# A change to a kernel

A Trainium2 kernel in Tile. Each change is traced through the code before it is run; then its result is given, and at the end why.

## The inputs

From the reference program:

~~~python
D_MODEL = 1024
BATCH = 1
SEQ = 1024
DEPTH = 1
GRID_W = 64
CTX_LEN = 256
NA_HEADS = 8
NA_DH = 64
NA_W = NA_HEADS * NA_DH
NA_KH = 8
NA_KW = 16
GDN_HEADS = 4
GDN_DK = 128
GDN_DV = 128
GDN_W = GDN_HEADS * GDN_DV
GDN_QKV_W = 2 * GDN_HEADS * GDN_DK + GDN_W
GDN_CHUNK = 64
CONV_K = 5
ROPE_AXIS_DIM = GDN_DK // 2
ROPE_BASE = 10000.0
EPS = 1e-6
MIX_W = NA_W + GDN_W
IN_WIDTHS = (NA_W, NA_W, NA_W, NA_W, GDN_QKV_W, GDN_W, 2 * GDN_HEADS, 2 * GDN_HEADS)
IN_DIM = sum(IN_WIDTHS)
IN_SPLITS = tuple(int(s) for s in np.cumsum(IN_WIDTHS)[:-1])
kernel_name = 'hybrid_natten_gdn_diffusion_block'
_drawn_inputs = setup_inputs
def setup_inputs(seed: int = 0) -> dict:
    key = jax.random.key(seed)
    ks = jax.random.split(key, 16)
    f32 = jnp.float32
    nrm = lambda kk, shape, s: jax.random.normal(kk, shape, f32) * s
    x = nrm(ks[0], (BATCH, SEQ, D_MODEL), 1.0)
    c = nrm(ks[1], (BATCH, D_MODEL), 1.0)
    ctx = nrm(ks[2], (BATCH, CTX_LEN, D_MODEL), 1.0)
    c_ctx = nrm(ks[3], (D_MODEL,), 1.0)
    w_ada = nrm(ks[4], (DEPTH, D_MODEL, 3 * D_MODEL), 0.5 * D_MODEL ** -0.5)
    b_ada = nrm(ks[5], (DEPTH, 3 * D_MODEL), 0.01)
    g_pre = 1.0 + nrm(ks[6], (DEPTH, D_MODEL), 0.02)
    g_post = 1.0 + nrm(ks[7], (DEPTH, D_MODEL), 0.02)
    w_in = nrm(ks[8], (DEPTH, D_MODEL, IN_DIM), D_MODEL ** -0.5)
    conv_w = nrm(ks[9], (DEPTH, CONV_K, GDN_QKV_W), CONV_K ** -0.5)
    rpb = nrm(ks[10], (DEPTH, NA_HEADS, 2 * NA_KH - 1, 2 * NA_KW - 1), 0.1)
    A_log = jnp.log(jax.random.uniform(ks[11], (DEPTH, 2, GDN_HEADS), f32, 1.0, 16.0))
    dt = jnp.exp(jax.random.uniform(ks[12], (DEPTH, 2, GDN_HEADS), f32,
                                    math.log(1e-3), math.log(1e-1)))
    dt_bias = dt + jnp.log(-jnp.expm1(-dt))
    gdn_norm_w = 1.0 + nrm(ks[13], (DEPTH, GDN_DV), 0.02)
    w_out = nrm(ks[14], (DEPTH, MIX_W, D_MODEL), MIX_W ** -0.5)
    return {'x': x, 'c': c, 'ctx': ctx, 'c_ctx': c_ctx, 'w_ada': w_ada, 'b_ada': b_ada,
            'g_pre': g_pre, 'g_post': g_post, 'w_in': w_in, 'conv_w': conv_w, 'rpb': rpb,
            'A_log': A_log, 'dt_bias': dt_bias, 'gdn_norm_w': gdn_norm_w, 'w_out': w_out}
def setup_inputs(seed=0):
    import zlib
    import numpy as np
    out = dict(_drawn_inputs(seed))
    spreads = {}
    factors = {'b_ada': 4.821, 'g_pre': 6.551, 'g_post': 8.0, 'rpb': 8.0, 'gdn_norm_w': 8.0}
    for name, (base, spread) in spreads.items():
        noise = np.random.default_rng([zlib.crc32(name.encode()), seed]).standard_normal(out[name].shape)
        drawn = base * np.exp(spread * noise) if base else spread * noise
        out[name] = jnp.asarray(drawn.astype(out[name].dtype))
    for name, factor in factors.items():
        out[name] = (out[name] * factor).astype(out[name].dtype)
    return out
~~~

## The kernel

This version passes the check below. Parts that the changes do not touch are left out, as marked.

~~~python
import math
from contextlib import ExitStack
import ml_dtypes
import numpy as np
import concourse.bass as bass
import concourse.tile as tile
from concourse import mybir
from concourse._compat import with_exitstack
F32 = mybir.dt.float32
F32R = mybir.dt.float32r
I32 = mybir.dt.int32
AF = mybir.ActivationFunctionType
ALU = mybir.AluOpType
AX = mybir.AxisListType
PSUM = bass.MemoryType.PSUM
DRAM = bass.MemoryType.DRAM
P = 128
D = 1024
S = 1024
CT = 256
KC = 8
EPS = 1e-6
NEG = -1.0e30
NCOLS = (24, 32, 32, 24)
KCOL0 = (0, 8, 24, 40)
GCOL0 = (8, 0, 0, 0)
CTYPE = (0, 1, 1, 2)
GW = 497
RPB_FRONT = 136
RPB_LEN = 136 + 3720 + 136
SKEW = RPB_LEN + 240
# ... lines 32 to 70 left out
MOFF = {}
# ... lines 72 to 76 left out
MTOT = _o
W_PARTS = ([((1288, 248), (4096, 16)), ((0, P), (512, P)), ((1024, 264),)]
           + [((c, P),) for c in [1536] + [P * j + o for j in range(1, 4) for o in (0, 512, 1536)]
              + [2048 + P * j for j in range(12)] + [3584 + P * j for j in range(4)]])
W_OFF = {}
# ... lines 82 to 85 left out
def by_partition(w):
    return w.reshape(KC, P, -1).transpose(1, 0, 2)
# ... lines 88 to 111 left out
def bc(ap, shape):
    return ap.to_broadcast(shape)
MERGES = "0l 0t 1l 0z 0u 1t 0w 2l 0e 1z 1u 2t 1w 3l 1e 2z 2u 3t 2w 2e 3z 3u 3w 3e"
W_ORDER = [0, 3, 1, 2, 4, 5, 6, 7]
class K:
    def __init__(self, tc, I, out, dbg=None):
        self.tc, self.nc, self.I, self.out = tc, tc.nc, I, out
        self.dbg = dbg or {}
        self.na_first = None
        self.gm = {}
        self.gate = self.last_pe = self.last_hh = None
        self.seq = False
    def order(self, r, before):
        self.tc.add_manual_dep(r.ins, before, mybir.DependencyInfo(mybir.DependencyClass.NoSync,
                               mybir.DependencyReason.DATA), reason="order on a queue")
    def mm(self, *a, **k):
        r = self.nc.tensor.matmul(*a, **k)
        if self.seq:
            self.pe(r)
    def load(self, dst, src, gate=None):
        r = self.nc.sync.dma_start(dst, src)
        self.last_load = r.ins.name
        gate = gate or self.gate
        if gate:
            self.order(r, gate)
    def dump(self, name, ap):
        if name in self.dbg:
            self.nc.sync.dma_start(self.dbg[name], ap)
    def rsqrt(self, pool, x, n, tag, eps):
        y = pool.tile([P, n], F32, name=f"rq_y_{tag}", tag=f"rq_y{n}")
        self.nc.gpsimd.tensor_scalar(y, x, eps, None, ALU.add)
        self.nc.gpsimd.tensor_tensor(y, y, bc(self.mhalf, [P, n]), ALU.pow)
        return y
    def setup(self, ctx):
        tc, nc, I = self.tc, self.nc, self.I
        self.cp = ctx.enter_context(tc.tile_pool(name="cp", bufs=1, side="left"))
        self.dp = ctx.enter_context(tc.tile_pool(name="dp", bufs=1, space=DRAM))
        cp = self.cp
        c128 = cp.tile([P, 3 * P + 2], F32, name="c128")
# ... lines 151 to 155 left out
        self.cols = cp.tile([P, 117], F32, name="cols")
        self.gg_dram = self.dp.tile([1, D], F32, name="gg_dram")
        self.nwh = cp.tile([P, 1], F32, name="nwh")
        self.ones = cp.tile([P, 1], F32, name="ones")
        nc.gpsimd.memset(self.ones, 1.0)
        self.mhalf = cp.tile([P, 1], F32, name="mhalf")
        nc.gpsimd.memset(self.mhalf, -0.5)
    def phase0(self):
        tc, nc, I = self.tc, self.nc, self.I
        cp = self.cp
        self.hh = self.hp.tile([P, KC, S], F32R, name="hh")
        self.hl = self.hp.tile([P, KC, S], F32R, name="hl")
        self.chh = self.hp.tile([P, KC, CT], F32R, name="chh")
        self.chl = self.hp.tile([P, KC, CT], F32R, name="chl")
        np_, vp, ps = self.np, self.vp, self.ps
        self.v_dram = self.dp.tile([4, 64, 4, 512], F32, name="v_dram")
        self.gates = np_.tile([P, 10, 16], F32, name="gates")
        self.vcx = np_.tile([P, 2, 512], F32, name="vcx")
        with tc.tile_pool(name="p0", bufs=1, side="right", reuse_waits="tile") as p0:
            vt = p0.tile([P, P], F32, name="vt")
            nc.sync.dma_start(vt[:117], I["vecs"])
            pv = ps.tile([P, 512], F32, name="pv", tag="ta", bufs=3)
# ... lines 178 to 181 left out
            th = p0.tile([P, 16], F32, name="th")
            sc = self.sc = self.np.tile([P, 8, 32], F32, name="sc")
# ... lines 184 to 188 left out
            ss = p0.tile([P, 4], F32, name="ss")
            raw = p0.tile([P, KC, 512], F32, name="raw")
            xt = {}
            g0, g1 = [2, 3, 4, 5], [6, 7, 8, 9]
            def chain(dst, src):
                self.load(dst, src)
                self.gate = self.last_load
            def load_x(t):
                x = p0.tile([P, D], F32, name=f"x{t}", tag="x", bufs=4)
                chain(x, I["x"][(t - 2) * P:(t - 1) * P, :])
                sq = p0.tile([P, D], F32, name=f"sq{t}", tag="sq", bufs=1)
                nc.scalar.activation(sq, x, AF.Square, accum_out=ss[:, t - 2:t - 1])
                xt[t] = x
            def norms(ts, rb, ss):
                n = len(ts)
                r = self.rsqrt(p0, ss, n, f"x{ts[0]}", D * EPS)
                rr = p0.tile([P, D], F32, name=f"rr{ts[0]}", tag="sq", bufs=1).rearrange("p (a b) -> p a b", b=P)
                nc.vector.tensor_scalar(rr[:, :n, :], bc(r[:, :n].unsqueeze(2), [P, n, P]), float(D) ** 0.5, None, ALU.mult)
                pt = ps.tile([P, 512], F32, name=f"prr{ts[0]}", tag="tb", bufs=2)
                for i in range(n):
                    nc.tensor.transpose(pt[:, i * P:(i + 1) * P], rr[:, i, :], self.ident)
                nc.scalar.copy(rb, pt[:, :n * P])
            def turn(t, k):
                tag, bufs = (("ta", 3), ("pj", 3))[k > 0]
                pt = ps.tile([P, 4, P], F32, name=f"pt{t}_{k}", tag=tag, bufs=bufs)
                for i in range(4):
                    nc.tensor.transpose(pt[:, i, :], xt[t][:, (k + i) * P:(k + i + 1) * P], self.ident)
                return pt
            def modulate(rw, hi, lo, k, w, rb, alt=True):
                m = hi.shape[-1]
                a, b = am[:, k, w:w + 1], ab[k // 2][:, 0, k % 2, w:w + 1]
                nc.vector.scalar_tensor_tensor(rw, rw, a, rb[:, :m], ALU.mult, ALU.mult)
                if k % 2 and alt:
                    nc.scalar.activation(rw, rw, AF.Identity, bias=b)
                    nc.scalar.copy(hi, rw)
                    nc.gpsimd.tensor_tensor(lo, rw, hi.bitcast(F32), ALU.subtract)
                else:
                    self.last_hh = nc.scalar.activation(hi, rw, AF.Identity, bias=b).ins.name
                    nc.vector.scalar_tensor_tensor(lo, rw, b, hi.bitcast(F32), ALU.add, ALU.subtract)
# ... lines 228 to 231 left out
            rbt = lambda nm: p0.tile([P, 512], F32, name=f"rb{nm}", tag="rb", bufs=2)
            rb = rbt("a")
            am = p0.tile([P, 8, 2], F32, name="am")
            ab = []
            wt = {c: p0.tile([P, KC, 2 * P], F32R, name=f"wqk_{c}") for c in "hl"}
            wv = ([], [])
            wqk = [tuple([w[:, k, P * i:P * i + P] for k in range(KC)] for w in wt.values()) for i in range(2)]
            at = lambda nm, tag, b: ps.tile([P, 512], F32, name=nm, tag=tag, bufs=b)
            pvs = {t: at(f"pv{t}_1", "pj" if t < 5 else "ta", 3) for t in g0}
            pqk = [at(f"p{c}0_0", "ta", 3) for c in "qk"]
            def ada(q):
                par = at(f"par{q}", "tb", 2)
                for k2 in range(0, KC, 2):
                    wa = p0.tile([P, 2, 2, 256], F32, name=f"wada{q}{k2}", tag="wada", bufs=7)
# ... lines 246 to 259 left out
                rows = p0.tile([P, 512], F32, name=f"rows{q}", tag="rows", bufs=1)
# ... lines 261 to 267 left out
                abh = p0.tile([P, 2, 2, 2], F32, name=f"ab{q}")
# ... lines 269 to 276 left out
            def products(q):
                ks = range(2 * q, 2 * q + 2)
                for t in g0:
                    self.mm_tok(pvs[t][:, :264], wv, 0, 264, self.nat_tok(t - 2), ks)
                    if t % 2:
                        yield
                for i in range(2):
                    self.mm_qk(pqk[i], wqk[i], i, 0, ks)
            def load_rows(src, nm, ss, tag, bufs):
                for i in range(src.shape[0] // P):
                    x = p0.tile([P, D], F32, name=f"xr{nm}{i}", tag=tag, bufs=bufs)
                    chain(x, src[i * P:i * P + P, :])
                    self.order(nc.scalar.activation(x, x, AF.Square, accum_out=ss[:, i:i + 1]), self.last_hh)
            def load_t(src, nm, tag, bufs, kk):
                r = []
                for k in range(0, KC, kk):
                    w = p0.tile([P, kk, D // kk], F32, name=f"xt{nm}{k}", tag=tag, bufs=bufs)
                    chain(w, src[:, k:k + kk, :])
                    r.extend(w[:, j, :] for j in range(kk))
                return r
            def gate_w(c0):
                w = [p0.tile([P, KC, P], F32, name=f"wg{c0}{c}", tag="wada", bufs=7).bitcast(F32R) for c in "hl"]
                for k in (0, 4):
                    self.load_w(self.wp, c0, P, f"gz{c0}{k}", load=chain, ks=range(k, k + 4), dst=[v[:, k:k + 4, :] for v in w])
                return [[v[:, k, :] for k in range(KC)] for v in w]
# ... lines 302 to 310 left out
            ss1, ssc = (p0.tile([P, n], F32, name=f"ss{n}_") for n in (4, 2))
# ... lines 312 to 352 left out
        self.g_dram = self.dp.tile([P, SKEW], F32, name="g_dram")
# ... lines 354 to 358 left out
    def res_gate(self, cv, ps, q):
        nc, I = self.nc, self.I
        n = 256 * q
        st = lambda nm: self.wp.tile([P, 512], F32, name=nm, tag="st", bufs=4)
        par = ps.tile([P, 512], F32, name=f"parg{q}", tag="ta", bufs=3)[:, :256]
# ... lines 364 to 372 left out
        rows = cv.tile([P, 256], F32, name=f"growg{q}", tag="grow", bufs=1)
# ... lines 374 to 378 left out
        pg = ps.tile([P, 512], F32, name=f"pg{q}", tag="ta", bufs=3)
# ... lines 380 to 383 left out
    def load_w(self, pool, c0, n, tag, bufs=(3, 4, 4), halves=2, load=None, ks=None, dst=None):
# ... lines 385 to 387 left out
        for k0 in [ks[0]] if ks else range(0, KC, kk):
            wt = lambda c, dt, nb: pool.tile([P, 528], dt, name=f"w{c}_{tag}_{k0}", tag=f"w{c}", bufs=nb)[
# ... lines 390 to 403 left out
    def mm_chan(self, ps, w, hh, hl, t0, n, perm=False, ks=range(KC)):
        nc = self.nc
        his, los = w
        for k in ks:
            wh, wl = his[k], los[k]
            xh, xl = hh[:, k, t0:t0 + n], hl[:, k, t0:t0 + n]
            if perm:
                xh, xl = (v.rearrange("p (a t c) -> p t a c", a=8, t=4) for v in (xh, xl))
            self.mm(ps, wh, xh, start=(k == 0), stop=False)
            self.mm(ps, wh, xl, start=False, stop=False)
            self.mm(ps, wl, xh, start=False, stop=(k == KC - 1))
    def mm_tok(self, ps, w, c0, n, xsel, ks=range(KC)):
        nc = self.nc
        his, los = w
        for k in ks:
            wh, wl = his[k][:, c0:c0 + n], los[k][:, c0:c0 + n]
            xh, xl = xsel(k)
            self.mm(ps, xh, wh, start=(k == 0), stop=False)
            self.mm(ps, xl, wh, start=False, stop=False)
            self.mm(ps, xh, wl, start=False, stop=(k == KC - 1))
    def nat_tok(self, t):
        return lambda k: (self.hh[:, k, t * P:(t + 1) * P], self.hl[:, k, t * P:(t + 1) * P])
    def ctx_tok(self, t):
        return lambda k: (self.chh[:, k, t * P:(t + 1) * P], self.chl[:, k, t * P:(t + 1) * P])
    def values(self, pool, w, n, tiles):
        for t in tiles:
            sel = self.nat_tok(t - 2) if t >= 2 else self.ctx_tok(t)
            pv = self.ps.tile([P, 512], F32, name=f"pv{t}_{n}", tag="pj", bufs=3)
            self.mm_tok(pv[:, :264], w, 0, 264, sel)
            self.values_out(t, n, pv)
    def values_out(self, t, n, pv):
        nc = self.nc
        m = 264 if n == 0 else 248
        if t >= 2:
            vt = self.wp.tile([P, 512], F32, name=f"vt{t}_{n}", tag="st", bufs=4)
# ... lines 439 to 446 left out
    def mm_qk(self, ps, w, i, gr, ks=range(KC)):
        if gr == 2:
            self.mm_chan(ps[:, :CT], w, self.chh, self.chl, 0, CT, ks=ks)
        elif i:
            self.mm_chan(ps, w, self.hh, self.hl, 512 * gr, 512, ks=ks)
        else:
            self.mm_chan(ps.rearrange("p (t a c) -> p t a c", t=4, a=8), w, self.hh, self.hl, 512 * gr, 512, perm=True,
                         ks=ks)
    def qk_out(self, p, i, gr, src):
# ... lines 456 to 458 left out
        hi, lo = (self.wp.tile([P, 512], F32R, name=f"s{c}_{'qk'[i]}{p}{gr}", tag="st", bufs=4)[:, :n] for c in "hl")
# ... lines 460 to 467 left out
    def na_proj(self, ap, ps, pairs):
        for p in pairs:
            for i in range(2):
                w = self.load_w(self.wp, 512 * i + P * p, P, f"n{'qk'[i]}{p}")
                for gr in (2, 0, 1)[1 - i:]:
                    pq = ps.tile([P, 512], F32, name=f"p{'qk'[i]}{p}_{gr}", tag="pj", bufs=3)
                    self.mm_qk(pq, w, i, gr)
                    self.qk_out(p, i, gr, pq)
                    yield
            yield from self.gate_proj(ap, ps, p, 1536 + P * p)
    def gate_proj(self, ap, ps, j, c0, w=None):
        nc = self.nc
        w = w or self.load_w(self.wp, c0, P, f"gz{j}")
        for gr in range(2):
            pz = ps.tile([P, 512], F32, name=f"pz{j}_{gr}", tag="pj", bufs=3)
            self.mm_chan(pz, w, self.hh, self.hl, 512 * gr, 512)
            z = self.wp.tile([P, 512], F32, name=f"st_z{j}{gr}", tag="st", bufs=4)
            nc.scalar.activation(z, pz, AF.Tanh, scale=0.5)
            nc.vector.scalar_tensor_tensor(z, z, 1.0, pz, ALU.add, ALU.mult)
            nc.sync.dma_start(self.z_dram[P * j:P * j + P, 512 * gr:512 * gr + 512], z)
            yield
    def na_load(self, na, p):
# ... lines 490 to 493 left out
        for hh in range(2):
            r0 = P * p + 64 * hh
            kk = na.tile([P, S + CT], F32, name=f"kk{p}_{hh}", tag=f"kk{hh}")
# ... lines 497 to 499 left out
            for i, c in enumerate("hl"):
                q = na.tile([P, S], F32, name=f"q{c}{p}_{hh}", tag=f"q{c}{hh}")
# ... lines 502 to 507 left out
        for hh in range(2):
            gt = na.tile([P, GW], F32, name=f"gt{p}_{hh}", tag=f"gt{hh}")
# ... lines 510 to 512 left out
        vv = na.tile([P, 2 * S], F32, name=f"vv{p}", tag="vv").rearrange("p (t n d) -> p t n d", t=4, n=4)
# ... lines 514 to 518 left out
    def pe(self, r):
        if self.last_pe:
            self.order(r, self.last_pe)
        self.last_pe = r.ins.name
    def na_attn(self, na, ps):
        nc = self.nc
        def load(p):
            qk, gts, vv = self.na_pairs.pop(p) if p in self.na_pairs else self.na_load(na, p)
            self.na_first = self.na_first or self.last_load
            self.na_last = self.last_load
            return qk, gts, vv
        def load_z(p, rt):
            zs[p, rt] = na.tile([P, 512], F32, name=f"zs{p}_{rt}", tag=f"zs{rt}", bufs=1)
            self.load(zs[p, rt], self.z_dram[P * p:P * p + P, 512 * rt:512 * rt + 512])
        self.gms, self.gmi = [self.nw.tile([P, 640], F32, name=f"gm{i}") for i in range(3)], 0
# ... lines 534 to 541 left out
        def values(j):
            p, rt, ct = units[j]
            if ct == 0:
                po[p, rt] = ps.tile([P, 4, P], F32, name=f"po{p}_{rt}", tag="po", bufs=1)
# ... lines 546 to 549 left out
            rs = self.nw.tile([P, 8], F32, name=f"rs{p}_{rt}", tag="rs", bufs=2)
            nc.vector.tensor_scalar(rs, sums[p, rt].rearrange("p a b -> p (a b)"), 2.0, None, ALU.mult)
            nc.vector.reciprocal(rs, rs)
            rb[j] = self.nw.tile([P, 640], F32, name=f"rb{p}_{rt}", tag="pt", bufs=3)[:, :512].rearrange(
                "p (a b) -> p a b", a=8)
            nc.gpsimd.tensor_copy(rb[j], bc(rs.unsqueeze(2), [P, 8, 64]))
        def end(j):
            p, rt, _ = units[j]
            pt = ps.tile([P, 512], F32, name=f"prt{p}_{rt}", tag="po", bufs=1)
# ... lines 559 to 569 left out
            if p == 2:
                self.clock += 4
                w = [self.pf.tile([P, n], F32, name=f"early_{t}", tag=t)[:, :D]
# ... lines 573 to 578 left out
        for i in range(2 * len(units) + 3):
            if i < 2 * len(units):
                j, hh = divmod(i, 2)
                p, rt, ct = units[j]
                if (ct, hh) == (0, 0):
                    sums[p, rt] = self.nw.tile([P, 4, 2], F32, name=f"sums{p}_{rt}", tag="sums", bufs=2)
# ... lines 585 to 598 left out
    def split_w(self, k, hi, lo):
        self.wo[k] = (hi.bitcast(F32R), lo.bitcast(F32R))
        self.split_later(self.I["w_out"][k * P:(k + 1) * P, :], hi, lo)
    def split_later(self, src, hi, lo):
        self.pieces.extend((src[:, o:o + 512], hi[:, o:o + 512], lo[:, o:o + 512]) for o in (0, 512))
        self.load_pieces()
    def load_pieces(self):
        while self.pieces and len(self.staged) < 2:
            src, hi, lo = self.pieces.pop(0)
            self.nraw += 1
            raw = self.g3.tile([P, 512], F32, name=f"raw{self.nraw}", tag="wor", bufs=2)
            self.load(raw, src, self.na_last)
            self.staged.append((self.clock, raw, hi, lo))
    def split_piece(self, n=1, wait=0):
        nc = self.nc
        self.clock += 1
        for _ in range(n):
            if not self.staged or self.clock - self.staged[0][0] < wait:
                return
            _, raw, hi, lo = self.staged.pop(0)
            self.order(nc.scalar.copy(hi.bitcast(F32R), raw), self.last_exp)
            nc.gpsimd.tensor_tensor(lo.bitcast(F32R), raw, hi, ALU.subtract)
            self.load_pieces()
    def split_m(self, k, z, o=0):
        nc = self.nc
        if k not in self.ms:
            if k == 3:
                w = self.g3.tile([P, 18, P], F32, name=f"m{k}", tag="kq", bufs=2).rearrange("p t c -> p (t c)")
                w = w[:, :D], w[:, D:2 * D]
            else:
                w = [self.g3.tile([P, 10, P], F32, name=f"m{c}{k}", tag="kt", bufs=2).rearrange("p t c -> p (t c)")[:, :D]
# ... lines 630 to 634 left out
    def na_scores(self, ps, p, rt, ct, hh, pair, sums):
# ... lines 636 to 650 left out
        sc = ps.tile([P, 1024], F32, name=f"sc{p}_{u}_{hh}", tag="sc", bufs=1)
# ... lines 652 to 659 left out
        nm = self.nw.tile([P, 1], F32, name=f"nm{p}_{u}_{hh}", tag="nm", bufs=4)
        pt = self.nw.tile([P, 640], F32, name=f"pt{p}_{u}_{hh}", tag="pt", bufs=3)
# ... lines 662 to 665 left out
    def na_turn(self, ps, nm, m, pt):
        nc = self.nc
        pc = ps.tile([P, 256], F32, name=f"tc{nm}", tag="tc", bufs=1)
        pl = ps.tile([P, 384], F32, name=f"tr{nm}", tag="tr", bufs=1)
        for cc in range(2):
            self.pe(nc.tensor.transpose(pc[:, cc * P:(cc + 1) * P], pt[:, 384 + cc * P:384 + (cc + 1) * P], self.ident))
        tcx = self.nw.tile([P, 2, P], F32, name=f"tcx{nm}", tag="tcx", bufs=3)
# ... lines 673 to 676 left out
        tl = self.nw.tile([P, 384], F32, name=f"tl{nm}", tag="tl", bufs=3)
        nc.scalar.copy(tl[:m, :], pl[:m, :])
        return tl, tcx
    def na_values(self, p, rt, ct, vv, turned, po):
        nc = self.nc
        m = 4 * NCOLS[ct]
        for cc in range(2):
            for hh in (1, 0):
                hb = 64 * hh
                self.pe(nc.tensor.matmul(po[hb:hb + 64, ct, :], self.vcx[:, cc, P * p + hb:P * p + hb + 64],
                                         turned[hh][1][:, cc, :], start=(cc == 0), stop=False, tile_position=(0, hb)))
        for rc in range(3):
            for hh in (1, 0):
                hb = 64 * hh
                self.pe(nc.tensor.matmul(po[hb:hb + 64, ct, :], vv[:m, ct, rt + rc, hb:hb + 64],
                                         turned[hh][0][:m, rc * P:(rc + 1) * P],
                                         start=False, stop=(rc == 2), tile_position=(0, hb)))
    def phase2(self):
        tc, nc, I = self.tc, self.nc, self.I
        ps = self.ps
        with tc.tile_pool(name="cv", bufs=1, side="right", reuse_waits="tile") as cv:
            self.yd = {}
            rope = cv.tile([P, 1536], F32, name="rope")
            nc.sync.dma_start(rope, I["rope"])
            self.ssq = self.cp.tile([P, 4, 8], F32, name="ssq")
            self.fill, self.ready = self.projections(cv), []
            kq, conv, toks = {}, {}, {}
            def step(h, c):
                if c in "QKV":
                    i = "QKV".index(c)
                    conv[c] = self.conv(cv, ps, 4 * i + h, f"{'qkv'[i]}{h}", i > 0)
                elif c == "p":
                    next(self.fill)
                elif c == "G":
                    self.gate_prep(cv, ps)
                elif c == "F":
                    self.delta_front(cv, ps, h, kq[h])
                elif c == "R":
                    self.res_gate(cv, ps, h)
                elif c == "T":
                    toks[h] = self.qk_tok(cv, ps, h, conv["Q"], conv["K"], rope)
                elif c == "B":
                    kq[h] = self.qk_back(cv, ps, h, toks[h])
                else:
                    for t0 in (0, 2, 6):
                        n = 2 if t0 == 0 else 4
                        pt = ps.tile([P, 4, P], F32, name=f"vtp{h}_{t0}", tag="tb", bufs=2)
                        for t in range(t0, t0 + n):
                            nc.tensor.transpose(pt[:, t - t0, :], conv["V"][:, self.col(t):self.col(t) + P], self.ident)
                        vs = self.wp.tile([P, 512], F32, name=f"vs{h}_{t0}", tag="st", bufs=4).rearrange("p (t c) -> p t c", t=4)
                        nc.scalar.activation(vs[:, :n, :], pt[:, :n, :], AF.Copy, scale=0.5)
                        nc.sync.dma_start(self.vt_dram[h][:, t0:t0 + n, :], vs[:, :n, :])
            blocks = iter(())
            for h in range(4):
                for c in "QK":
                    step(h, c)
                    next(blocks, None)
                for _ in blocks:
                    pass
                step(h - 1, "F") if h else step(h, "G")
                if h > 1:
                    blocks = self.inv_groups((h - 2,), lambda nm, n: cv.tile([P, n], F32, name=nm, tag=nm[:2]))
                for c in "RVppTppUB":
                    step(h, c)
                    next(blocks, None)
            step(3, "F")
            for _ in blocks:
                pass
    def projections(self, pool):
        for h in range(1, 4):
            yield from self.gate_proj(pool, self.ps, 4 + h, 3584 + P * h)
        yield from self.na_proj(pool, self.ps, [1])
        w = self.load_w(self.wp, [(1024, 264)], 264, "nv0", halves=4)
        for t in range(2, 12, 2):
            self.values(pool, w, 0, [t % 10, t % 10 + 1])
            yield
        self.ready.append(True)
        yield from self.na_proj(pool, self.ps, [2, 3])
    def conv(self, cv, ps, chunk, tag, has_ctx):
        nc = self.nc
        w = self.load_w(self.wp, 2048 + P * chunk, P, f"g{tag}")
        xp = cv.tile([P, 1286], F32, name=f"xp_{tag}", tag="xp", bufs=2)
        acc = cv.tile([P, 1282], F32, name=f"acc_{tag}", tag="acc", bufs=3)
        s0 = 0 if has_ctx else 258
        if has_ctx:
            nc.gpsimd.memset(xp[:, 0:2], 0.0)
        nc.gpsimd.memset(xp[:, 258:260], 0.0)
        nc.gpsimd.memset(xp[:, 1284:1286], 0.0)
        if has_ctx:
            pc = ps.tile([P, 512], F32, name=f"gpc_{tag}", tag="pj", bufs=3)
            self.mm_chan(pc[:, :CT], w, self.chh, self.chl, 0, CT)
            nc.scalar.copy(xp[:, 2:258], pc[:, :CT])
        for gr in range(2):
            pl = ps.tile([P, 512], F32, name=f"gpl_{tag}{gr}", tag="pj", bufs=3)
            self.mm_chan(pl, w, self.hh, self.hl, 512 * gr, 512)
            nc.scalar.copy(xp[:, 260 + 512 * gr:772 + 512 * gr], pl)
        wc = lambda tap: self.cols[:, 48 + 12 * tap + chunk:49 + 12 * tap + chunk]
        av = acc[:, s0:]
        nc.scalar.activation(av, xp[:, s0 + 2:1284], AF.Copy, scale=wc(2))
        for tap in (0, 1, 3, 4):
            nc.vector.scalar_tensor_tensor(av, xp[:, s0 + tap:s0 + tap + 1282 - s0], wc(tap), av, ALU.mult, ALU.add)
        nc.scalar.activation(xp[:, s0:1282], av, AF.Tanh, scale=0.5)
        nc.vector.scalar_tensor_tensor(av, xp[:, s0:1282], 1.0, av, ALU.add, ALU.mult)
        return acc
    @staticmethod
    def col(t):
        return t * P if t < 2 else t * P + 2
    def qk_tok(self, cv, ps, h, qa, ka, rope):
        nc, col = self.nc, self.col
        toks = []
        for which, acc in ((1, qa), (0, ka)):
            groups = ((2, 4), (6, 4)) if which else ((0, 2), (2, 4), (6, 4))
            first, m = groups[0][0], 10 - 2 * which
            ss = self.ssq[:, h, :] if which else cv.tile([P, m], F32, name=f"ss{h}", tag="ss", bufs=2)
            pts = []
            for t0, n in groups:
                pt = ps.tile([P, 4, P], F32, name=f"tp{h}_{which}_{t0}", tag="ta", bufs=3)
                for t in range(t0, t0 + n):
                    nc.tensor.transpose(pt[:, t - t0, :], acc[:, col(t):col(t) + P], self.ident)
                tok = cv.tile([P, 4, P], F32, name=f"tok{h}_{which}_{t0}", tag="tok", bufs=6)
                if which:
                    nc.scalar.copy(tok, pt)
                for t in range(n):
                    sq = cv.tile([P, P], F32, name=f"sq{h}_{which}{t0 + t}", tag="sq", bufs=1)
# ... lines 801 to 804 left out
            for t0, n, pt, tok in pts:
# ... lines 806 to 808 left out
                if t0:
                    rot = cv.tile([P, 4, P], F32, name=f"rot{h}_{which}{t0}", tag="sr", bufs=2)
# ... lines 811 to 820 left out
    def qk_back(self, cv, ps, h, toks):
        nc = self.nc
        kq = cv.tile([P, 18, P], F32, name=f"kq{h}", tag="kq", bufs=1)
        for which, t0, n, tok in toks[2:] + toks[:2]:
            pb = ps.tile([P, 4, P], F32, name=f"tb{h}_{which}_{t0}", tag="tb", bufs=2)
# ... lines 826 to 833 left out
    def gate_prep(self, vp, ps):
        tc, nc, I = self.tc, self.nc, self.I
        gt = self.gates
        T = lambda nm, pool=vp: pool.tile([P, 4, 2, 10], F32, name=nm)
        cp = self.cp
        gv = lambda lo: gt[:, :, lo:lo + 8].rearrange("p t (d h) -> p h d t", d=2)
        sm = vp.tile([P, 2, 4, 2], F32, name="sm")
# ... lines 841 to 865 left out
        ea = vp.tile([P, 4, 2], F32, name="ea")
        nc.scalar.activation(ea, sm[:, 0], AF.Exp)
        nc.vector.scalar_tensor_tensor(v8(g), v8(y), -1.0, b8(ea), ALU.mult, ALU.mult)
        pg = ps.tile([P, 512], F32, name="pgc", tag="ta", bufs=3)
# ... lines 870 to 882 left out
        pgt = ps.tile([P, 512], F32, name="pgt", tag="ta", bufs=3)
        nc.tensor.transpose(pgt[:80, :P], fl(gc), self.ident)
        gct = vp.tile([P, P], F32, name="gct", tag="sq")[:80]
        nc.vector.tensor_copy(gct, pgt[:80, :P])
        self.gc_dram = self.dp.tile([80, P], F32, name="gc_dram")
        nc.sync.dma_start(self.gc_dram, gct)
    def delta_front(self, g3, ps, h, kq):
        nc = self.nc
        gcd = self.gc_dram[:, :]
        for t0 in range(0, 10, 2):
            em = g3.tile([P, 2, 2, P], F32, name=f"em{h}_{t0}", tag="em", bufs=5)
# ... lines 894 to 900 left out
            pk = ps.tile([P, 2, 2, P], F32, name=f"pk{h}_{t0}", tag="ta", bufs=3)
# ... lines 902 to 907 left out
            pm = g3.tile([P, 2, 2, P], F32, name=f"pm{h}_{t0}", tag="pm", bufs=2)
            qe = g3.tile([P, 2, 2, P], F32, name=f"qe{h}_{t0}", tag="qe", bufs=2) if t0 else None
# ... lines 910 to 924 left out
    def inv_load(self, g, ab):
        nc = self.nc
        n = min(120, 320 - 120 * g)
        nc.sync.dma_start(ab[:n], self.ab_dram[120 * g:120 * g + n])
        ab = ab[:n].rearrange("p (a b) -> p a b", a=32)
        return ab
    def inv_groups(self, gs, tile):
        abs_ = [self.inv_load(g, tile(f"ab{g}", S)) for g in gs]
        vbs = [tile(f"vb{g}", S) for g in gs]
        tb = tile(f"tb{gs[0]}", 256 * len(gs))
        yield
        yield from self.inv_blocks(gs, abs_, vbs, [tb[:, 256 * i:256 * i + 256] for i in range(len(gs))])
    def inv_blocks(self, gs, abs_, vbs, tbs):
# ... lines 938 to 955 left out
        for g, vb in zip(gs, vbs):
            self.yd[g] = self.dp.tile([vb.shape[0], 32, 32], F32, name=f"yd{g}")
            nc.sync.dma_start(self.yd[g], vb)
    def inv_merge(self, g3, ps, h):
        nc = self.nc
        pm = []
        for d in range(2):
            pool, tag = (g3, f"pm{d}") if h % 2 else (self.pf, f"kk{d}")
            pm.append(pool.tile([P, 10, P], F32, name=f"pmf{h}_{d}", tag=tag))
            nc.sync.dma_start(pm[d][0:96], self.pm_dram[h][0:96, d])
        if h == 0:
            self.vls = [self.pf.tile([P, S], F32, name=f"vl{i}", tag=f"q{c}") for i, c in enumerate(("l0", "h1"))]
            self.tms = [g3.tile([P, 10, P], F32, name=f"tm{i}") for i in range(3)]
            self.xo = g3.tile([P, 10, 64], F32, name="xo")
# ... lines 970 to 975 left out
        vd, ld = (g3.tile([P, 2, 10, 32], F32, name=f"{c}d{h}", tag=f"{c}d", bufs=2) for c in "vl")
# ... lines 977 to 979 left out
        vx = self.pf.tile([P, S], F32, name=f"vx{h}", tag="ql1")
# ... lines 981 to 989 left out
        zt = g3.tile([P, 2, 10, 32], F32, name=f"zt{h}", tag="zt", bufs=1)
        for d in range(2):
            pz = ps.tile([P, 10, 32], F32, name=f"tz{h}_{d}", tag="ta", bufs=3)
# ... lines 993 to 1006 left out
        for d in range(2):
            pu = ps.tile([P, 10, 32], F32, name=f"tu{h}_{d}", tag="tb", bufs=2)
# ... lines 1009 to 1020 left out
        z2 = g3.tile([P, 2, 10, 64], F32, name=f"z2{h}", tag="z2", bufs=1)
        A, B = slice(0, 64), slice(64, 128)
        parts = [(d, t0, 5) for d in range(2) for t0 in (0, 5)]
        for d, t0, n in parts:
            pz = ps.tile([P, 8, 64], F32, name=f"tz2{h}_{d}{t0}", tag="ta", bufs=3)
# ... lines 1026 to 1030 left out
        for t0 in (0, 5):
            pus = [ps.tile([P, 8, 64], F32, name=f"tu2{h}_{d}{t0}", tag="tb", bufs=2) for d in range(2)]
# ... lines 1033 to 1042 left out
    def delta_load(self, g3, h):
        nc = self.nc
        tl = lambda nm, n, b: g3.tile([P, n, P], F32, name=f"{nm}{h}", tag=nm, bufs=b)
# ... lines 1046 to 1053 left out
        if h == 0:
            self.rho = self.rsqrt(self.cp, self.ssq.rearrange("p h t -> p (h t)"), 32, "rho", 4 * EPS)
            self.rho2 = self.cp.tile([P, 32], F32, name="rho2")
            nc.gpsimd.tensor_tensor(self.rho2, self.rho, self.rho, ALU.mult)
        return kq, v, kt_, *(w.rearrange("p (d t) c -> p d t c", d=2) for w in (tm, qe))
    def delta_scan(self, g3, ps):
# ... lines 1060 to 1063 left out
        for h in range(4):
            ops, st, seen = nxt, [None, None], set()
            o = g3.tile([P, 8, P], F32, name=f"o{h}", tag="o", bufs=2)
            self.ovar = g3.tile([P, 8], F32, name=f"ovar{h}", tag="ovar", bufs=2)
            chain = [ps.tile([P, 512], F32, name=f"pa{h}_{d}", tag=f"pa{d}", bufs=1)[:, :P] for d in range(2)]
            for i in range(10):
                if i == 3 and h < 3:
                    nxt = self.delta_load(g3, h + 1)
                if (h, i) == (3, 1):
                    w = [g3.tile([P, n, P], F32, name=f"early_{t}", tag=t, bufs=2).rearrange("p t c -> p (t c)")
# ... lines 1074 to 1082 left out
    def delta_step(self, g3, ps, h, i, ts, ops, st, chain, o, seen, ends):
# ... lines 1084 to 1089 left out
        for d, t, pa in dirs:
            if i < 9:
                kd.append(g3.tile([P, P], F32, name=f"kd{nm[d]}", tag="kdt", bufs=3))
# ... lines 1093 to 1096 left out
            if d:
                vb = g3.tile([P, P], F32, name=f"vb{nm[d]}", tag="vbt", bufs=2)
# ... lines 1099 to 1101 left out
            if i:
                self.pe(nc.tensor.matmul(pa, kq[:, t, :], st[d], start=True, stop=True))
                y.append(g3.tile([P, P], F32, name=f"y{nm[d]}", tag="yt", bufs=2))
# ... lines 1105 to 1107 left out
        def by_queries():
            for (d, t, pa), s in zip(dirs, old):
                self.pe(nc.tensor.matmul(po[:, d, 0, :], kq[:, t + 8, :], s, start=True, stop=True))
# ... lines 1111 to 1115 left out
        if i == 2:
            next(ends, None)
            po = self.po = ps.tile([P, 2, 2, P], F32, name=f"pos{h}", tag="os", bufs=1)
        for d, t, pa in dirs:
            self.pe(nc.tensor.matmul(pa, tm[:, d, t, :], y[d], start=True, stop=True))
            vn.append(g3.tile([P, P], F32, name=f"vn{nm[d]}", tag="vnt", bufs=4))
# ... lines 1122 to 1128 left out
        if i < 9:
            for d, t, pa in dirs:
                self.pe(nc.tensor.matmul(pa, kd[d], vn[d], start=True, stop=True))
                sn = g3.tile([P, P], F32, name=f"s{nm[d]}", tag=f"st{d}", bufs=3)
# ... lines 1133 to 1153 left out
    def squares(self, g3, h, o, ts):
        for t in ts:
            sq = g3.tile([P, P], F32, name=f"osq{h}_{t}", tag="osq", bufs=1)
            self.nc.scalar.activation(sq, o[:, t, :], AF.Square, accum_out=self.ovar[:, t:t + 1])
    def delta_end(self, g3, ps, h, o):
        nc = self.nc
        zg = g3.tile([P, S], F32, name=f"zg{h}", tag="zg", bufs=1)
# ... lines 1161 to 1169 left out
        for gr in range(2):
# ... lines 1171 to 1173 left out
            pt = ps.tile([P, 4, P], F32, name=f"ot{h}_{gr}", tag="os", bufs=1)
# ... lines 1175 to 1187 left out
    def phase4(self, p4, ps, last):
        nc, I = self.nc, self.I
        g3 = self.g3
        tl = lambda c, k: p4.tile([P, D], F32, name=f"{c}{k}")
        gt = lambda tag, n: g3.tile([P, n, P], F32, name=f"fin{tag}", tag=tag, bufs=2).rearrange("p t c -> p (t c)")
# ... lines 1193 to 1195 left out
        raws = self.pf.tile([P, 2 * S], F32, name="mr", tag="vv")
        raws = [raws[:, :D], raws[:, D:]] + [p4.tile([P, D], F32, name=f"mr{i}") for i in range(2)]
# ... lines 1198 to 1204 left out
        def split_in():
            for i, k in enumerate(ms):
                raw = raws[i % 4]
                mh, ml = (tl(c, k).bitcast(F32R) for c in ("mh", "ml"))
                self.order(nc.scalar.copy(mh, raw), self.last_exp)
                nc.vector.tensor_tensor(ml, raw, mh.bitcast(F32), ALU.subtract)
                self.ms[k] = (mh, ml)
                if i + 4 < len(ms):
                    load_m(i + 4)
                yield
        tags = ["sc", "sc", "tc", "tr", "po", "pa0", "pa1", "os"]
        xs = []
        def products(py, t, n, ks):
            tt, nn = slice(t * P, (t + 1) * P), slice(512 * n, 512 * n + 512)
            for k in ks:
                (mh, ml), (wh, wl) = self.ms[k], self.wo[k]
                nc.tensor.matmul(py, mh[:, tt], wh[:, nn], start=(k == W_ORDER[0]), stop=False)
                nc.tensor.matmul(py, ml[:, tt], wh[:, nn], start=False, stop=False)
                nc.tensor.matmul(py, mh[:, tt], wl[:, nn], start=False, stop=(k == W_ORDER[-1]))
        for tg in range(0, 8, 4):
            tns = [(t, n) for t in range(tg, tg + 4) for n in range(2)]
            pys = {}
            def new(tn, tag):
                t, n = tn
                if tag != "sc":
                    pys[tn] = ps.tile([P, 512], F32, name=f"py{t}_{n}", tag=tag, bufs=1)
                elif n == 0:
                    w = ps.tile([P, 1024], F32, name=f"py{t}", tag=tag, bufs=1)
                    pys[t, 0], pys[t, 1] = w[:, :512], w[:, 512:]
            rest = W_ORDER
            if tg == 0:
# ... lines 1236 to 1241 left out
                for i, k in enumerate(W_ORDER[:6]):
# ... lines 1243 to 1247 left out
                    if i == 3:
                        self.split_w(7, g3.tile([P, 8, P], F32, name="wh7", tag="o", bufs=2).rearrange(
# ... lines 1250 to 1253 left out
                ggb = g3.tile([P, D], F32, name="ggb", tag="zg", bufs=1)
                gd = self.gg_dram[:, :]
                nc.sync.dma_start(ggb, bass.AP(gd.tensor, gd.offset, [[0, P], [1, D]]))
                products(pys[tns[7]], *tns[7], W_ORDER[:6])
                for tn in tns:
                    products(pys[tn], *tn, [W_ORDER[6]])
                rest = W_ORDER[7:]
                w = g3.tile([P, 16, P], F32, name="finx", tag="qe", bufs=1).rearrange("p t c -> p (t c)")
                xs = [(w[:, D * i:D * i + D], gt("v", 10)[:, :D]) for i in range(2)]
            else:
                for tn, tag in zip(tns, tags):
                    new(tn, tag)
            for tn in tns:
                products(pys[tn], *tn, rest)
                t, n = tn
                if n:
                    self.out_tile(p4, t, [pys[t, n] for n in range(2)], ggb,
                                  *xs[t % 2])
    def out_tile(self, p4, t, py, ggb, x, y):
        nc, I = self.nc, self.I
        nc.sync.dma_start(x, I["x"][t * P:(t + 1) * P, :])
        ss = p4.tile([P, 2], F32, name=f"yss{t}", tag="yss", bufs=2)
        for n in range(2):
            nn = slice(512 * n, 512 * n + 512)
            nc.scalar.activation(y[:, nn], py[n], AF.Square, accum_out=ss[:, n:n + 1])
            nc.vector.tensor_tensor(y[:, nn], py[n], ggb[:, nn], ALU.mult)
        v = p4.tile([P, 1], F32, name=f"yv{t}", tag="yv", bufs=2)
        nc.vector.tensor_tensor(v, ss[:, 0:1], ss[:, 1:2], ALU.add)
        r = self.rsqrt(p4, v, 1, f"y{t}", D * EPS)
        for n in range(2):
            nn = slice(512 * n, 512 * n + 512)
            nc.vector.scalar_tensor_tensor(y[:, nn], y[:, nn], r, x[:, nn], ALU.mult, ALU.add)
            nc.sync.dma_start(self.out[t * P:(t + 1) * P, nn], y[:, nn])
    def phase_a2(self):
        tc, ps = self.tc, self.ps
        with tc.tile_pool(name="a2", bufs=1, side="right", reuse_waits="tile") as ap:
            ready = self.ready
            buf = lambda nm, tag, n: self.pf.tile([P, n], F32, name=f"{nm}_{tag}", tag=tag)
            def blocks():
                vv = buf("ab", "vv", 2 * S)
                yield from self.inv_groups((2,), lambda nm, n: buf("tb2", "qh0", n) if n < S else vv[:, :S] if "ab" in nm
                                           else vv[:, S:])
                self.mk = self.pf.tile([P, MTOT], mybir.dt.bfloat16, name="mk")
                self.load(self.mk, self.I["masks"])
                while len(ready) < 4:
                    yield
                self.na_pairs = {0: self.na_load(None, 0)}
                yield
            def merges():
                heads = [self.inv_merge(ap, ps, h) for h in range(4)]
                for c in MERGES.split():
                    h = int(c[0])
                    while c[1:] == "l" and (8 * h + 7) // 12 not in self.yd:
                        yield
                    next(heads[h])
                    if c[1:] == "e":
                        ready.append(h)
                    yield
            pr, gens = self.fill, (blocks(), merges())
            credit = [0.0, 0.0]
            first = True
            for _ in range(3):
                next(pr)
            for _ in pr:
                for i, (g, r) in enumerate(zip(gens, (3, 3))):
                    credit[i] += r
                    while credit[i] > 0:
                        if i:
                            with tc.high_priority(offset=200):
                                next(g, None)
                        elif first:
                            first = False
                            with tc.high_priority(offset=300):
                                next(g, None)
                        else:
                            next(g, None)
                        credit[i] -= 1
            for g in gens:
                for _ in g:
                    pass
    def phase_b(self):
        tc = self.tc
        g3 = self.g3
        self.wo, self.ms, self.pieces, self.staged, self.clock, self.nraw = {}, {}, [], [], 0, 0
        self.last_pe = None
        with tc.tile_pool(name="bs", bufs=1, space=PSUM, reuse_waits="tile") as ps:
            sc = self.delta_scan(g3, ps)
            with tc.tile_pool(name="nw", bufs=1, side="left", reuse_waits="tile") as self.nw, \
                 tc.tile_pool(name="na", bufs=1, side="right", reuse_waits="tile") as na:
                done = 0
                for i, _ in enumerate(self.na_attn(na, ps)):
                    while done < min(118, 1 + max(0, i - 2) * 117 // 127):
                        next(sc)
                        done += 1
            with tc.tile_pool(name="p4", bufs=1, side="right", reuse_waits="tile") as p4:
                self.phase4(p4, ps, sc)
    def run(self):
        tc = self.tc
        with ExitStack() as ctx:
            self.setup(ctx)
            dt = lambda nm, shape: self.dp.tile(shape, F32, name=nm)
            self.kq_dram = [dt(f"kq_dram{h}", [P, 18, P]) for h in range(4)]
            self.pm_dram = [dt(f"pm_dram{h}", [P, 2, 10, P]) for h in range(4)]
            self.kt_dram = [dt(f"kt_dram{h}", [P, 10, P]) for h in range(4)]
            self.vt_dram = [dt(f"vt_dram{h}", [P, 10, P]) for h in range(4)]
            self.tm_dram = [dt(f"tm_dram{h}", [P, 2, 10, P]) for h in range(4)]
            self.qe_dram = [dt(f"qe_dram{h}", [P, 2, 8, P]) for h in range(4)]
            self.qk_dram = self.dp.tile([2, 512, S + S + CT], F32, name="qk_dram")
            self.ab_dram = dt("ab_dram", [320, 1024])
            self.z_dram = dt("z_dram", [D, S])
            self.m_dram = dt("m_dram", [D, S])
            with tc.tile_pool(name="np", bufs=1, side="right", reuse_waits="tile") as self.np, ExitStack() as fx:
                with tc.tile_pool(name="wp", bufs=1, side="left", reuse_waits="tile") as self.wp, \
                     tc.tile_pool(name="hp", bufs=1, side="left", reuse_waits="tile") as self.hp, \
                     tc.tile_pool(name="as", bufs=1, space=PSUM, reuse_waits="tile") as self.ps:
                    with tc.tile_pool(name="vp", bufs=1, side="right", reuse_waits="tile") as self.vp:
                        self.phase0()
                    self.phase2()
                    self.pf = fx.enter_context(tc.tile_pool(name="pf", bufs=1, side="right", reuse_waits="tile"))
                    self.phase_a2()
                with tc.tile_pool(name="g3", bufs=1, side="left", reuse_waits="tile") as self.g3:
                    self.phase_b()
@with_exitstack
def hybrid_kernel(ctx, tc, I, out, dbg=None):
    K(tc, I, out, dbg).run()
def kernel(**inputs):
    import concourse.bacc as bacc
    from concourse.bass_utils import run_bass_kernel_spmd
    nc = bacc.Bacc("TRN2", target_bir_lowering=False, num_devices=1)
    arrays = layout_inputs(inputs)
    I = {k: nc.dram_tensor(f"in_{k}", v.shape, mybir.dt.from_np(v.dtype), kind="ExternalInput").ap()
         for k, v in arrays.items()}
    out = nc.dram_tensor("out_y", (S, D), F32, kind="ExternalOutput").ap()
    with tile.TileContext(nc, schedule_with_timeline_sim=True) as tc:
        hybrid_kernel(tc, I, out)
    r = run_bass_kernel_spmd(nc, [{f"in_{k}": v for k, v in arrays.items()}], core_ids=[0])
    return r.results[0]["out_y"].reshape(1, S, D)
~~~

## The check

Each version is built for the chip and then run in the instruction-level simulator with its race detector on. The run must end, and the outputs must be finite and agree with the reference within bounds. A version can fail by a data race, a semaphore race, a deadlock, NaN or inf, wrong values, a read of memory that it has not written, or a refusal by the build. The simulator fills memory that was never written with NaN and refuses most reads of bytes that still belong to an earlier tile. Tile gives a tile its slot at its first write; tiles of one tag take their slots in the order in which the code first writes them, while other ready work may be reordered; a deadlock over slots is found when the kernel is built.

## Change 1, to the kernel above

~~~diff
--- before.py
+++ after.py
@@ -736,7 +736,7 @@
                 step(h - 1, "F") if h else step(h, "G")
                 if h > 1:
                     blocks = self.inv_groups((h - 2,), lambda nm, n: cv.tile([P, n], F32, name=nm, tag=nm[:2]))
-                for c in "RVppTppUB":
+                for c in "RppTVBppU":
                     step(h, c)
                     next(blocks, None)
             step(3, "F")
~~~

### Trace

1. The single hunk reorders the step string in `phase2` from R V p p T p p U B to R p p T V B p p U. No instruction is added or removed. It touches the SBUF tags "acc" (bufs=3), "xp" (2), "tok" (6), "kq" (1), "st" (4), "sr", "sq", the weight tags of `load_w` and the PSUM tags "pj", "ta", "tb". It also moves the `next(blocks, None)` points relative to each step. There are no explicit semaphores.

2. Is every name defined before use? "T" runs `self.qk_tok(cv, ps, h, conv["Q"], conv["K"], rope)`, and Q and K are made in the earlier `for c in "QK"` loop. "B" reads `toks[h]`, and T is at position 4, B at 6. "U" falls to the `else` branch and reads `conv["V"]`, with V at 5 and U at 9 of the same h. `step(h - 1, "F")` reads `kq[h - 1]`, written by B in the trip before. Each read follows its writer.

3. Generator counts. Both strings have four "p" and nine letters, so `next(self.fill)` runs 16 times in either version. Yields in `projections`: 3×2 = 6 from the gates, 2+3+2 = 7 from `na_proj([1])`, 5 from the values loop, 14 from pairs 2 and 3, total 32. The 16th call lands in the values loop at t=6, so `phase_a2` resumes at the same place and no StopIteration arises.

4. Tag "acc", three slots. The write order is still Q0, K0, V0, Q1, K1, V1. Q(h) and K(h) are last read in T(h), V(h) in U(h). Q1 and K1 can take the slots of Q0 and K0 (freed by T0), V1 that of V0 (U0). For h=3, V3 can take the slot that U2 frees. All of these readers come earlier in code order. At V(h), T(h) has already been traced, so the pressure is lower than before.

5. Tag "tok", six slots. T makes 2 + 3 = 5 tiles per head through `cv.tile([P, 4, P], F32, ..., tag="tok", bufs=6)`. They live until B. Now only V lies between T and B, and `conv` uses "xp", "acc", "pj" and weight tiles, none of them tok, "sr" or "kq". T(h+1) comes after B(h) as before.

6. Tag "kq", `bufs=1`. kq(h) is written at B(h) and read in F(h), traced in trip h+1 after Q and K. B(h+1) follows F(h) in code order. Can F(h) wait on anything behind B(h+1)? It takes "em", "pm", "qe" and "ta" tiles, whose earlier users are F(h-1), R(h) and T(h), all traced before it.

7. PSUM. The banks stay 3 + 3 + 2 = 8. Does a "ta" tile from T stay live across V? The `pts` list is local to `qk_tok`, at most three per `which`, and B reads `tok`, not `pt`. V uses only "pj". The "tb" order changes from U(h), B(h) to B(h), U(h). Each `pb` is local to `qk_back`, and each `vtp` is emptied by `nc.scalar.activation(vs[:, :n, :], pt[:, :n, :], AF.Copy, scale=0.5)` within its own t0 trip. Neither is held across a step, and Tile tracks the accesses per bank.

8. Weight slots are the real suspicion. A generator holds `w` across a `yield` while `conv` calls `load_w` on the same tags (`tag=f"w{c}"`, default `bufs=(3, 4, 4)`). V used to run after 4h fill steps and now runs after 4h+2.
h=0: after 2 steps gate 5 is complete, so no matmul still needs w.
h=1: after 6 steps gate 7 is complete.
h=2: steps 7, 8 are q, steps 9, 10, 11 are k, so after 10 the k weights are held with one group left.
h=3: step 14 loads nv0 (264 columns, `halves=4`), held through V3 and into `phase_a2`.

9. Can those holds fill the tag? A tile has 528 elements. A 128-column load is 8×128 = 1024 per partition, at least two tiles each for hi and lo. At h=2, two held plus two new fit in four slots. nv0 is 8×264 = 2112 = 4×528, which is four tiles per half. If they shared the four-slot tags, V3's load would wait for readers at steps 15 to 18, traced later, and that is a slot cycle if those readers are ordered behind V3's conv. In the old order V3 came after step 12, before nv0, and no `conv` follows trip 3, so the old order never met this.

10. The body of `load_w` is left out. The printed line allocates per `k0` as `pool.tile([P, 528], dt, ..., tag=f"w{c}", bufs=nb)`, with the tag depending only on c, not on the `tag` argument, and both calls use `self.wp` and the default bufs. So nv0 takes four hi and four lo tiles of tags with at most four slots. `self.values(pool, w, 0, ...)` reads all KC chunks on each trip through t=10. V3's hi tile needs a slot that frees only after step 18. Step 17 and 18 come in `phase_a2`, and their `pv` tiles of tag "pj" must be first written after `gpc_v3`, which needs V3's weights. That closes the cycle.

11. Weighing: names, counts, acc, tok, kq and PSUM close. The weight-slot cycle at V3 holds on every schedule, since tiles of "pj" are first written in code order. The forecast is a slot deadlock found at build.

Verdict before the run: it deadlocks (chance of passing: 6 in 100).

### Result

The version deadlocked.

~~~text
DeadlockException: Deadlock detected!
Tile wh_gv3_0_3749 (needed by I-3752, InstTensorCopy from kernel.py::396) is waiting for a slot of tag 'wh' of pool 'wp' (bufs=4); all of that tag's slots are held by wh_nv0_0_3566, wh_nv0_2_3572, wh_nv0_4_3578, wh_nv0_6_3584.
Tile wr_nq2_4_4300 (needed by I-4303, InstDMACopy from kernel.py::394) is waiting for a slot of tag 'wr' of pool 'wp' (bufs=3); all of that tag's slots are held by wr_gv3_0_3748, wr_gv3_4_3754, wr_nq2_0_4294.
If the tiles on a line above must be live at the same time, raise bufs= for their tag or give some of them another tag.
  line 1387, in kernel: with tile.TileContext(nc, schedule_with_timeline_sim=True) as tc:
~~~

## Trying a fix

Steps 9 and 10 found this: `wh_gv3_0` waits while the four `wh_nv0` tiles fill `bufs=4`; `wr_nq2_4` queues behind `wr_gv3_0` and `wr_gv3_4`. V3 must precede fill call 14, which loads nv0. Only trip 3 needs its second `p` after B.

~~~diff
--- before.py
+++ after.py
@@ -737,5 +737,5 @@
                 if h > 1:
                     blocks = self.inv_groups((h - 2,), lambda nm, n: cv.tile([P, n], F32, name=nm, tag=nm[:2]))
-                for c in "RppTVBppU":
+                for c in "RppTVBppU" if h < 3 else "RpTVBpppU":
                     step(h, c)
                     next(blocks, None)
~~~

V3 now follows call 13, where the last gate group of pair 1 ends its weights, so nv0 loads only after V3's matmuls are traced. Trip 3 keeps four `p`, nine letters and the T, V, B run. Trips 0 to 2 hold at most two generator tiles beside V's two. The remaining risk is a hidden race or slot wait from the moved B and U, on which the first run ended too early to speak. Chance of passing: 88 in 100.

The patched version passed the check.

The pass confirms that the slot cycle is gone; the patched version was not run on a chip. The patch cures the fault. It gives up trip 3's second `p` before T. Steps 9 and 10 found only the first of the two waits; the wait of `wr_nq2_4` comes from the message. Against "Only trip 3 needs its second `p` after B": placing it between V and B also puts V3 ahead of call 14. "V's two" rests on the partly left-out `load_w`. The string for all trips is another place to mend.

## Why change 1 failed

The deciding rule comes from the check: tiles of one tag are first written in code order. The `pv` tiles of fill calls 15 to 18 take tag "pj" after `gpc_v3`, so the readers that would free nv0's weights stand behind the conv that waits for them. That link is inferred from the code. Before the change, V3 followed call 12, when the generator held only the gate weights of pair 1.

On a chip. The build stops while the instructions are being ordered, so no program exists and nothing reaches a chip.

The trace in hindsight. Steps 8 to 10 decided it, and they hold: V3 after fill step 14, four nv0 tiles in a four-slot tag, and the "pj" order.

Step 9's tile counts and step 10's reading of `bufs` rested on the partly left-out `load_w`. The message confirms four 'wh' tiles for nv0 and `bufs=4`, and names two 'wr' tiles of V3. It says nothing of the lo tag. Step 6 places F(h) in trip h+1, which is false for h=3: `step(3, "F")` runs after the loop. That has no part in the fault. Steps 5 to 7 assumed tile lifetimes in the partly left-out `qk_tok`, `qk_back` and `delta_front`; the message blames none of those tags, and the patched version, which keeps the new order of trips 0 to 2, passed.

To carry over. When steps are reordered around calls that advance a generator, count at which yield each moved step lands and which tiles the generator holds across that yield. If the held tiles leave fewer slots of a tag than the moved step needs, check whether their remaining readers are ordered behind that step.
